# Moving the whole-value sums of the normalised hidden rows from GpSimd to the Vector engine, earlier in the residual phase, and starting the first FFN products on high parts alone

A Trainium2 kernel in raw Bass, reviewed for correctness before it was run.

## The reference

~~~python
import math
import jax, jax.numpy as jnp
from jax import lax
import numpy as np
D_MODEL = 1024
BATCH = 1
SEQ = 1024
DEPTH = 1
ATTN_HEADS = 8
ATTN_HEAD_DIM = 64
ATTN_V_DIM = 2 * ATTN_HEAD_DIM
ATTN_WIDTH = ATTN_HEADS * 2 * ATTN_HEAD_DIM
Q_BLOCK = 128
CONV_WIDTH = 512
CONV_K = 3
POOL_WINDOWS = (2, 4, 8, 16)
POOL_GROUP = 128
POOL_WIDTH = POOL_GROUP * len(POOL_WINDOWS)
N_BRANCH = 3
D_FF = -(-8 * D_MODEL // (3 * 256)) * 256
EPS = 1e-6
OFF_Q = 0
OFF_K = OFF_Q + ATTN_WIDTH
OFF_V = OFF_K + ATTN_WIDTH
OFF_CB = OFF_V + ATTN_WIDTH
OFF_CC = OFF_CB + CONV_WIDTH
OFF_CH = OFF_CC + CONV_WIDTH
OFF_POOL = OFF_CH + CONV_WIDTH
OFF_GATE = OFF_POOL + POOL_WIDTH
IN_COLS = OFF_GATE + N_BRANCH * D_MODEL
kernel_name = "hybrid_diffattn_conv_pool_gated"
def rms_norm(x, g):
    xf = x.astype(jnp.float32)
    y = xf * lax.rsqrt(jnp.mean(xf * xf, axis=-1, keepdims=True) + EPS)
    return (y * g.astype(jnp.float32)).astype(x.dtype)
def diff_attention(q, k, v, lam, subln_g, lambda_init):
    b, s = q.shape[0], q.shape[1]
    nb = s // Q_BLOCK
    scale = ATTN_HEAD_DIM ** -0.5
    qb = (q * scale).reshape(b, nb, Q_BLOCK, ATTN_HEADS, 2, ATTN_HEAD_DIM)
    qb = qb.transpose(1, 0, 3, 4, 2, 5)
    kt = k.transpose(0, 2, 3, 1, 4)
    vt = v.transpose(0, 2, 1, 3)
    k_pos = jnp.arange(s)
    def block(args):
        q_blk, i = args
        q_pos = i * Q_BLOCK + jnp.arange(Q_BLOCK)
        sc = jnp.einsum('bhcqd,bhckd->bhcqk', q_blk, kt).astype(jnp.float32)
        causal = k_pos[None, :] <= q_pos[:, None]
        sc = jnp.where(causal, sc, -jnp.inf)
        p = jax.nn.softmax(sc, axis=-1)
        p_diff = p[:, :, 0] - lam * p[:, :, 1]
        return jnp.einsum('bhqk,bhkv->bhqv', p_diff.astype(vt.dtype), vt)
    o = lax.map(block, (qb, jnp.arange(nb)))
    o = rms_norm(o, subln_g) * (1.0 - lambda_init)
    return o.transpose(1, 0, 3, 2, 4).reshape(b, s, ATTN_HEADS * ATTN_V_DIM)
def short_conv(u, w):
    s = u.shape[1]
    up = jnp.pad(u, ((0, 0), (CONV_K - 1, 0), (0, 0)))
    return sum(up[:, j:j + s] * w[j] for j in range(CONV_K))
def multiscale_pool(u, pool_w, pool_scale):
    s = u.shape[1]
    uf = u.astype(jnp.float32)
    cs = jnp.cumsum(uf, axis=1)
    t = jnp.arange(1, s + 1, dtype=jnp.float32)[None, :, None]
    outs = []
    for gi, w in enumerate(POOL_WINDOWS):
        sl = slice(gi * POOL_GROUP, (gi + 1) * POOL_GROUP)
        cg = cs[..., sl]
        prev = jnp.pad(cg, ((0, 0), (w, 0), (0, 0)))[:, :s]
        mean = (cg - prev) / jnp.minimum(t, float(w))
        d = (mean - uf[..., sl]).astype(u.dtype)
        outs.append(jnp.einsum('bsc,cd->bsd', d, pool_w[gi]))
    return jnp.concatenate(outs, axis=-1) * pool_scale
def setup_inputs(seed: int = 0) -> dict:
    key = jax.random.key(seed)
    ks = jax.random.split(key, 24)
    f32 = jnp.float32
    nrm = lambda k, shape, fan_in: jax.random.normal(k, shape, f32) * fan_in ** -0.5
    gain = lambda k, shape: 1.0 + 0.02 * jax.random.normal(k, shape, f32)
    L, D = DEPTH, D_MODEL
    return {
        "x": jax.random.normal(ks[0], (BATCH, SEQ, D), f32),
        "g_pre_mix": gain(ks[1], (L, D)),
        "w_in": nrm(ks[2], (L, D, IN_COLS), D),
        "b_gate": 0.02 * jax.random.normal(ks[3], (L, N_BRANCH * D), f32),
        "lambda_q1": 0.1 * jax.random.normal(ks[4], (L, ATTN_HEAD_DIM), f32),
        "lambda_k1": 0.1 * jax.random.normal(ks[5], (L, ATTN_HEAD_DIM), f32),
        "lambda_q2": 0.1 * jax.random.normal(ks[6], (L, ATTN_HEAD_DIM), f32),
        "lambda_k2": 0.1 * jax.random.normal(ks[7], (L, ATTN_HEAD_DIM), f32),
        "subln_g": gain(ks[8], (L, ATTN_V_DIM)),
        "w_attn_proj": nrm(ks[9], (L, ATTN_WIDTH, D), ATTN_WIDTH),
        "conv_w": nrm(ks[10], (L, CONV_K, CONV_WIDTH), CONV_K),
        "w_conv_proj": nrm(ks[11], (L, CONV_WIDTH, D), CONV_WIDTH),
        "pool_w": nrm(ks[12], (L, len(POOL_WINDOWS), POOL_GROUP, POOL_GROUP), POOL_GROUP),
        "pool_scale": 1.0 + 0.1 * jax.random.normal(ks[13], (L, POOL_WIDTH), f32),
        "w_pool_proj": nrm(ks[14], (L, POOL_WIDTH, D), POOL_WIDTH),
        "w_out": nrm(ks[15], (L, D, D), D),
        "g_post_mix": gain(ks[16], (L, D)),
        "g_pre_ffn": gain(ks[17], (L, D)),
        "w_gate_up": nrm(ks[18], (L, D, 2 * D_FF), D),
        "w_down": nrm(ks[19], (L, D_FF, D), D_FF),
        "g_post_ffn": gain(ks[20], (L, D)),
    }
def reference(x, g_pre_mix, w_in, b_gate, lambda_q1, lambda_k1, lambda_q2, lambda_k2,
              subln_g, w_attn_proj, conv_w, w_conv_proj, pool_w, pool_scale, w_pool_proj,
              w_out, g_post_mix, g_pre_ffn, w_gate_up, w_down, g_post_ffn):
    b, s, d = x.shape
    for l in range(DEPTH):
        xn = rms_norm(x, g_pre_mix[l])
        z = jnp.einsum('bsd,dc->bsc', xn, w_in[l])
        q = z[..., OFF_Q:OFF_K].reshape(b, s, ATTN_HEADS, 2, ATTN_HEAD_DIM)
        k = z[..., OFF_K:OFF_V].reshape(b, s, ATTN_HEADS, 2, ATTN_HEAD_DIM)
        v = z[..., OFF_V:OFF_CB].reshape(b, s, ATTN_HEADS, ATTN_V_DIM)
        lambda_init = 0.8 - 0.6 * math.exp(-0.3 * l)
        lam = (jnp.exp(jnp.sum(lambda_q1[l].astype(jnp.float32) * lambda_k1[l].astype(jnp.float32)))
               - jnp.exp(jnp.sum(lambda_q2[l].astype(jnp.float32) * lambda_k2[l].astype(jnp.float32)))
               + lambda_init)
        y_attn = diff_attention(q, k, v, lam, subln_g[l], lambda_init)
        gb = z[..., OFF_CB:OFF_CC]
        gc = z[..., OFF_CC:OFF_CH]
        hc = z[..., OFF_CH:OFF_POOL]
        y_conv = gb * short_conv(gc * hc, conv_w[l])
        y_pool = multiscale_pool(z[..., OFF_POOL:OFF_GATE], pool_w[l], pool_scale[l])
        gates = jax.nn.sigmoid(z[..., OFF_GATE:] + b_gate[l]).reshape(b, s, N_BRANCH, d)
        merged = (gates[:, :, 0] * jnp.einsum('bsc,cd->bsd', y_attn, w_attn_proj[l])
                  + gates[:, :, 1] * jnp.einsum('bsc,cd->bsd', y_conv, w_conv_proj[l])
                  + gates[:, :, 2] * jnp.einsum('bsc,cd->bsd', y_pool, w_pool_proj[l]))
        mix = jnp.einsum('bsd,de->bse', merged, w_out[l])
        x = x + rms_norm(mix, g_post_mix[l])
        hn = rms_norm(x, g_pre_ffn[l])
        gu = jnp.einsum('bsd,df->bsf', hn, w_gate_up[l])
        hf = jax.nn.silu(gu[..., :D_FF]) * gu[..., D_FF:]
        ff = jnp.einsum('bsf,fd->bsd', hf, w_down[l])
        x = x + rms_norm(ff, g_post_ffn[l])
    return x
_drawn_inputs = setup_inputs
def setup_inputs(seed=0):
    import zlib
    import numpy as np
    out = dict(_drawn_inputs(seed))
    spreads = {}
    factors = {'b_gate': 8.0,
     'lambda_k1': 4.161,
     'lambda_q2': 4.429,
     'subln_g': 6.254,
     'g_post_mix': 3.472,
     'g_pre_ffn': 3.462,
     'g_post_ffn': 18.538,
     'pool_scale': 2.692}
    for name, (base, spread) in spreads.items():
        noise = np.random.default_rng([zlib.crc32(name.encode()), seed]).standard_normal(out[name].shape)
        drawn = base * np.exp(spread * noise) if base else spread * noise
        out[name] = __import__('jax').numpy.asarray(drawn.astype(out[name].dtype))
    for name, factor in factors.items():
        out[name] = (out[name] * factor).astype(out[name].dtype)
    return out
~~~

## The kernel before

This version passed the check below.

Parts that the change does not touch are left out, as marked.

~~~python
import math
from contextlib import ExitStack, contextmanager
import concourse.bass as bass
from concourse import mybir
F32 = mybir.dt.float32
F32R = mybir.dt.float32r
ALU = mybir.AluOpType
ACT = mybir.ActivationFunctionType
AX_X = mybir.AxisListType.X
P = 128
HALF = 512
EPS = 1e-6
HIGHEST = 3.0e38
MASKED = -1e30
WINDOWS = (2, 4, 8, 16)
HH, LL = 0, 1
PASSES = ((HH, HH), (HH, LL), (LL, HH))
class Count:
    def __init__(self):
        self.first, self.step, self.turn = 0, 0, 0
    def at(self, plus=0):
        v = self.first + plus
# ... lines 23 to 31 left out
@contextmanager
def turns(eng, n, advance):
    before = {c: c.first for c in advance}
    with eng.Fori(0, n) as turn:
# ... lines 36 to 48 left out
def build(nc, x, g_pre_mix, w_in, b_gate, lambda_q1, lambda_k1, lambda_q2, lambda_k2, subln_g,
          w_attn_proj, conv_w, w_conv_proj, pool_w, pool_scale, w_pool_proj, w_out, g_post_mix,
          g_pre_ffn, w_gate_up, w_down, g_post_ffn, out):
    _, S, D = x.shape
    HD = lambda_q1.shape[1]
    HV = 2 * HD
    HEADS = w_attn_proj.shape[1] // HV
    CW = conv_w.shape[2]
    CT = CW // P
    KT = D // P
    TT = S // P
    FF = w_down.shape[1]
    FT = FF // P
    FC = FT // 2
    LAMBDA_INIT = 0.8 - 0.6 * math.exp(-0.3 * 0)
    assert S == D == 2 * HALF and KT == TT == HEADS == 8 and HV == P and CT == len(WINDOWS) == 4 and FC == 11
    OFF_Q, OFF_K, OFF_V = 0, D, 2 * D
    OFF_CB = 3 * D
    OFF_CC, OFF_CH, OFF_POOL = OFF_CB + CW, OFF_CB + 2 * CW, OFF_CB + 3 * CW
    OFF_GATE = OFF_POOL + len(WINDOWS) * P
    G_TAIL = 2 * TT + 8
    G_ATTN = G_TAIL + 4
    G_CONV = G_ATTN + 2 * KT + 2 * 4
    G_POOL = G_CONV + 2 * KT
    G_FFN = G_POOL + 2 * KT + 2 * TT
    GROUPS = G_FFN + 4
    ctx = ExitStack()
    with ctx:
        def sem(name):
            return ctx.enter_context(nc.semaphore(name))
        BASE = 16512
# ... lines 80 to 82 left out
        RF = R2 + 65536
        RRAW = RF + 32768
        RRING = RRAW + 8192
        RT = RRING + 16384
        RM = RT + 4096
        RC = RM + 4 * 4096 + 32
# ... lines 89 to 98 left out
        S_AT = {3: R2, 2: R2 + 16384, 1: R2 + 32768, 4: R2 + 49152}
# ... lines 100 to 124 left out
        X_SLOTS = {"T3": RRAW, "B11": RRAW + 4096, "B21": RRING, "T2": RRING + 4096, "T4": RRING + 8192,
# ... lines 126 to 142 left out
        gates_raw = at("gates_raw", [P, 2, S], F32, R2 + 16384)
        y_row = at("y_row", [P, 2, HV], F32, RF + 28672)
        junk_o = at("junk_o", [P, HV], F32, RF + 28672 + 1024)
        u_lo = at("u_lo", [P, HV], F32, RF + 28672 + 1536)
        u_row = at("u_row", [P, 2, HV], F32, RF + 28672 + 2048)
        merged = at("merged", [P, KT, S], F32, RF)
        T_SLOTS = ("T3", "B11", "B21", "T2", "T4", "B22", "T1")
        t_op = {name: at(f"t_op_{name}", [P, 2, 4, P], F32R, RF + 4096 * j if j < 6 else RT)
                for j, name in enumerate(T_SLOTS)}
        pair = [at(f"pair{b}", [P, KT, 2 * P], F32, (RF + 24576, RRAW)[b]) for b in range(2)]
        b1_copy = at("b1_copy", [P, HALF], F32, RRING)
        a1_copy = at("a1_copy", [P, HALF], F32, RRING + 2048)
        a2_copy = at("a2_copy", [P, HALF], F32, RRING + 4096)
        up_sum = at("up_sum", [P, HALF], F32, RRING + 6144)
        hf_out = at("hf_out", [P, 2, S], F32, RRING + 8192)
        raw_first = at("raw_first", [P, KT // 2, 1024], F32, RM)
        raw_last = at("raw_last", [P, KT // 4, 1024], F32, RRING)
        raw = at("raw", [P, 2, 1024], F32, RRAW)
        ring = at("ring", [P, 2, 2, 1024], F32R, RRING)
# ... lines 162 to 196 left out
        ps = ctx.enter_context(nc.psum_tensor("ps", [P, 8, 512], F32))
        TB = (4, 5)
        U_BANK, PROJ_BANK = 6, 7
# ... lines 200 to 208 left out
        v_dram = nc.dram_tensor("v_scratch", (2, S, D), F32).ap()
        y_dram = nc.dram_tensor("y_scratch", (HEADS, P, 2 * S), F32).ap()
        x1_dram = nc.dram_tensor("x1_scratch", (S, D), F32).ap()
        gate_dram = nc.dram_tensor("gate_scratch", (3 * D, S), F32).ap()
        conv_dram = nc.dram_tensor("conv_scratch", (CW, S), F32).ap()
        u_dram = nc.dram_tensor("u_scratch", (4 * P, S), F32).ap()
        s_dram = nc.dram_tensor("s_scratch", (7, FC * P, HALF), F32).ap()
# ... lines 216 to 260 left out
        gate_landed = [sem(f"gate_landed{i}") for i in range(3)]
        late_landed = [sem(f"late_landed{i}") for i in range(6)]
        u_landed = sem("u_landed")
        s_summed, s_hi, s_lo = sem("s_summed"), sem("s_hi"), sem("s_lo")
        pair_landed = [sem(f"pair_landed{b}") for b in range(2)]
        t_summed, t_hi, t_lo = sem("t_summed"), sem("t_hi"), sem("t_lo")
        products_done, copied, combined = sem("products_done"), sem("copied"), sem("combined")
        last_gate_read = sem("last_gate_read")
        silu_ready, hidden_ready = sem("silu_ready"), sem("hidden_ready")
        hn_wholes = sem("hn_wholes")
        hf_stored = [sem(f"hf_stored{i}") for i in range(4)]
        s_made = sem("s_made")
        wd_landed = {("B11", 0): (first_landed[0], 32), ("B11", 1): (first_landed[1], 32),
                     ("B11", 2): (first_landed[2], 32), ("B21", 0): (first_landed[3], 32),
                     ("B21", 1): (first_landed[4], 32), ("B21", 2): (first_landed[5], 32),
                     ("B12", 0): (first_landed[6], 32), ("B12", 1): (first_landed[7], 48),
                     ("B22", 0): (first_landed[7], 48), ("B12", 2): (x_pair_landed[0], 160),
                     ("B22", 1): (x_pair_landed[0], 160), ("B22", 2): (x_pair_landed[1], 144)}
        d_landed = [sem(f"d_landed{i}") for i in range(6)]
# ... lines 280 to 285 left out
        C_ORDER = [((0, 0), (0, 1), (1, 0), (1, 1))] * (KT // 2 - 1) + [((0, 0), (1, 0), (0, 1), (1, 1))]
        QUADS = 2 * FC - 1
        BANKS = ((4, 5, 6), (7, 0, 1))
        T_AT = {"T3": 1, "B11": 2, "B21": 3, "T2": 4, "T4": 5, "T1": 6, "B22": 7}
        def after(first, name):
            if first:
                return {"P7": 1, "P1": 2, "P2": 3, "P6": 4, "P4": 5, "P5": 6}[name]
            return {"P7": 1, "P1": 2, "P3 before": 3, "P2": 4, "P6": 5, "P4": 6, "P5": 7}[name]
        def corner(tile, name):
            k, c = int(name[1]) - 1, int(name[2]) - 1
            return tile[:, 4 * k:4 * k + 4, P * c:P * (c + 1)]
        XQ = [("G", OFF_GATE + 6 * P, 6 * P)]
# ... lines 298 to 302 left out
        NQ = len(XQ)
        X_QUAD_BANKS = (BANKS[1], BANKS[0])
# ... lines 305 to 320 left out
        DOWN = (("A11", "B11"), ("A12", "B21"), ("S2", "T2"), ("S1", "T1"), ("S4", "B22"), ("S3", "T3"), ("A22", "T4"))
        STEPS = 7 * FC
        X_BANKS, Y_BANKS = (2, 3, 4, 5), (6, 7, 0, 1)
        DOWN_BANKS = (X_BANKS, Y_BANKS, X_BANKS, X_BANKS, X_BANKS, Y_BANKS, Y_BANKS)
        LAST_QUAD = 7 * (QUADS - 1) - 1
        MAJOR = 4
        S_ROW = {name: j for j, (name, _) in enumerate(DOWN)}
        A_PART = {"A11": 0, "A12": 2, "A22": 3}
# ... lines 329 to 338 left out
        WD_GROUPS = {("B11", 0): (0, 4, grid[:, LL, 0:4, 1]), ("B11", 1): (4, 8, grid[:, HH, 0:4, 1]),
# ... lines 340 to 346 left out
        T_SUMS = [(14 + c, "T1", c) for c in range(FC)] + [(19 + c, "T2", c) for c in range(FC)]
        T_SUMS = sorted(T_SUMS, key=lambda made: made[0])
        T_SUMS += [(33 + c, "T3", c) for c in range(FC)] + [(44 + c, "T4", c) for c in range(FC)]
        T_NTH = {(name, c): j + 1 for j, (_, name, c) in enumerate(T_SUMS)}
# ... lines 351 to 364 left out
        def _(sp):
# ... lines 366 to 395 left out
            for q, (kind, col, _) in enumerate(XQ):
                if q < 2:
                    for b in range(2):
                        sp.wait_ge(v_landed[b], 32 * HEADS // 2)
                    sp.wait_ge(tr_free[0], TT + HEADS * TT)
                    sp.wait_ge(tr_free[1], TT + HEADS * (TT + TT // 2))
                else:
                    sp.wait_ge(xt_lo, 7 * (q - 1))
# ... lines 404 to 423 left out
                load(tile_of(w_out, P * j))
            load(tile_of(w_gate_up, 0))
            load(tile_of(w_gate_up, P))
            quad = Count()
            def load_pair(b, first, col):
                if not first:
                    wait_apart(sp, sp_passed, t_lo, quad.at(-1) * 7)
                sp.dma_start(pair[b][:, :, :], tile_of(w_gate_up, col, 2 * P)).then_inc(pair_landed[b], 16)
                quad.next()
            sp.wait_ge(m_lo, TT)
            load_pair(0, True, 2 * P)
            sp.wait_ge(w_lo, n.at())
            load_pair(1, True, FF)
            load_pair(1, False, 2 * P + FF)
            with turns(sp, FC - 2, {quad: 2}) as it:
                load_pair(0, False, it * (2 * P) + 4 * P)
                load_pair(1, False, it * (2 * P) + (4 * P + FF))
            def load_wd(name, j):
                c0, c1, dst = WD_GROUPS[name, j]
                rows = w_down[0].rearrange("(c f p) d -> f p c d", f=2, p=P)[int(name[1]) - 1]
                cols = slice(HALF * (int(name[2]) - 1), HALF * int(name[2]))
                sp.dma_start(dst, rows[:, c0:c1, cols]).then_inc(wd_landed[name, j][0], 16)
            def load_s(g):
# ... lines 447 to 454 left out
                sp.dma_start(s_piece(g), src).then_inc(d_landed[g % 6], 16)
            sp.wait_ge(groups_done, GROUPS)
            sp.wait_ge(t_lo, 7 * (QUADS - 1))
            load_wd("B11", 0)
            for g in range(4):
                load_s(g)
            load_wd("B11", 1)
            sp.wait_ge(products_done, LAST_QUAD + 1)
            load_s(4)
            load_s(5)
            sp.wait_ge(products_done, LAST_QUAD + 2)
            load_wd("B11", 2)
            load_wd("B21", 0)
            sp.wait_ge(products_done, LAST_QUAD + 4)
            load_wd("B21", 1)
            load_wd("B21", 2)
            sp.wait_ge(products_done, LAST_QUAD + 6)
            load_s(6)
            load_s(7)
# ... lines 474 to 480 left out
            load_s(11)
            sp.wait_ge(products_done, 7 * QUADS)
            load_wd("B22", 1)
            load_s(12)
# ... lines 485 to 497 left out
        def _(pool):
# ... lines 499 to 571 left out
            def store_y(par, h):
                pool.wait_ge(tr_free[1], heads_out.at(1) * (TT + TT // 2) + TT)
                pool.dma_start(y_dram[bass.ds(h, 1)].rearrange("a p c -> (a p) c"),
                               y_out[:, par].rearrange("p s t -> p (s t)").bitcast(F32)).then_inc(y_stored[par], 16)
                heads_out.next()
            def head(par, h, first=False, last=False):
                for i in range(TT):
                    if not (first and i < 2):
# ... lines 580 to 661 left out
            load_gate(1)
            pool.wait_ge(groups_done, G_ATTN)
            for b in range(4):
                pool.wait_ge(stage_stored[b], 16 * quads_of("GU", NQ))
# ... lines 666 to 671 left out
            for n in range(3, 18):
                gate_used(n - 3)
                load_gate(n)
            pool.wait_ge(groups_done, G_POOL)
            for j in range(6):
                pool.dma_start(late_gate[:, j, :], gate_dram[P * (18 + j):P * (19 + j), :])\
# ... lines 678 to 685 left out
            tile = Count()
            def residual(b, i, last=False):
                wait_apart(pool, pool_passed, squared, tile.at(TT + 1))
                rstd_of(b, 1)
                pool.wait_ge(x1_ready, tile.at(1))
                pool.dma_start(x1_dram[bass.ds(i * P, P), :], x1[:, b, :]).then_inc(x1_stored[b], 16)
                wait_apart(pool, pool_passed, x1_squared, tile.at(1))
                rstd_of(b, 2)
                if not last:
                    pool.wait_ge(x1_stored[b], tile.rounds(2, 2) * 16)
                    pool.wait_ge(hn_rows, tile.at(1))
                    pool.dma_start(x1[:, b, :], x_h[bass.ds((i + 2) * P, P), :]).then_inc(x_landed[b], 16)
                tile.next()
            with turns(pool, (TT - 2) // 2, {tile: 2, step: 4}) as it:
                residual(0, it * 2)
                residual(1, it * 2 + 1)
            residual(0, TT - 2, last=True)
            residual(1, TT - 1, last=True)
            pool.wait_ge(groups_done, G_FFN)
            for kept, half in ((4, 0), (1, 1)):
                pool.wait_ge(tr_free[0], TT + HEADS * TT + TT * (half + 1) // 2)
                pool.wait_ge(tr_free[1], TT + HEADS * (TT + TT // 2) + TT * (half + 1) // 2)
                pool.tensor_tensor(s_raw[kept][:, HH], hn[:, HH, 4:8, HALF * half:HALF * (half + 1)].bitcast(F32),
                                   hn[:, LL, 4:8, HALF * half:HALF * (half + 1)].bitcast(F32), ALU.add)\
                    .then_inc(hn_wholes, 1)
            hidden, made_n = Count(), Count()
            def store_chunk(c):
                rows = bass.ds(c * P, P)
                def store_a(name, nth):
                    k, half = int(name[2]) - 1, int(name[1]) - 1
                    wait_apart(pool, pool_passed, hidden_ready, hidden.at(nth))
                    pool.dma_start(s_dram[S_ROW[name], rows, :], hidden_part(k, half))\
                        .then_inc(hf_stored[A_PART[name]], 16)
                def store_s(name, nth):
# ... lines 720 to 761 left out
        def _(act):
# ... lines 763 to 810 left out
            for i in range(TT):
# ... lines 812 to 820 left out
                for half in range(2):
                    act.wait_ge(groups_done, g.at(1))
                    for a in range(2):
                        wait_for(act, v_stored[2 * a + half], 16 * i)
                    copy(v_out[:, HH, half, :], ps[:, g.slot(4), :]).then_inc(v_high, 1)
                    g.next()
            t, heads_out = Count(), Count()
            def proj_hi_of(par, which, half, first=False):
                act.wait_ge(proj_done, p.at(1))
                copy((kt, qt)[which][:, par, HH, HALF * half:HALF * (half + 1)], ps[:, proj_bank(first, half), :],
# ... lines 831 to 836 left out
            def first_gates():
                act.wait_ge(diff_ready, HEADS * TT)
                act.wait_ge(small_landed, 16 * 5)
                act.wait_ge(proj_lo, p.at())
# ... lines 841 to 843 left out
            def sigmoid_half(dst, bias_col):
                wait_apart(act, act_passed, groups_done, g.at(1))
                act.activation(dst, ps[:, g.slot(4), :], ACT.Sigmoid, bias=bias_col)\
                    .then_inc(evacuated[g.slot(4)], 1)
# ... lines 848 to 873 left out
            def y_hi(par, i):
# ... lines 875 to 877 left out
                transposed_hi(1, y_out[:, par, HH, P * i:P * (i + 1)].rearrange("p (k t) -> p k t", t=P), 1)
            def step_of(par, i, lag=0, first=False, last=False):
                if lag < 2 and not (first and i < 1):
                    wait_for(act, pv_done, t.at(-2))
# ... lines 882 to 1252 left out
        def _(dve):
# ... lines 1254 to 1530 left out
            dve.wait_ge(x_pair_landed[0], 16)
            dve.wait_ge(y_stored[1], 16 * HEADS // 2)
            x_sum("T3", 0)
            x_sum("T2", 0)
# ... lines 1535 to 1562 left out
            def pool_d(c):
# ... lines 1564 to 1573 left out
                dve.scalar_tensor_tensor(d_raw[:, w:S], src[:, 16 + w:16 + S], 1.0 / w, u_pad[:, c, 16 + w:16 + S],
                                         ALU.mult, ALU.subtract).then_inc(d_ready, 1)
                dve.tensor_tensor(d_raw[:, 0:w], first_w[:, 0:w], u_pad[:, c, 16:16 + w], ALU.subtract)\
                    .then_inc(d_ready, 1)
# ... lines 1578 to 1588 left out
            for m in range(KT):
# ... lines 1590 to 1597 left out
                for half in range(2):
                    dve.wait_ge(groups_done, g.at(1))
                    s = slice(HALF * half, HALF * (half + 1))
                    dve.tensor_tensor(merged[:, m, s], gate[:, s], ps[:, g.slot(4), :], ALU.mult)\
# ... lines 1602 to 1608 left out
            def merged_lo(i):
                slot = r.slot(2)
                dve.wait_ge(m_hi, r.at(1 - m_first))
                lo(ring[:, slot, LL, :].rearrange("p (k t) -> p k t", t=P), merged[:, :, bass.ds(i * P, P)],
                   ring[:, slot, HH, :].rearrange("p (k t) -> p k t", t=P)).then_inc(m_lo, 1)
                r.next()
            for j in range(KT):
# ... lines 1616 to 1618 left out
                for turn, (m1, half) in enumerate(order):
# ... lines 1620 to 1625 left out
                    gate = gate_of(KT + 2 * j + m1)
                    dve.wait_ge(groups_done, g.at(1))
                    dve.tensor_tensor(gated[:, turn % 2, :], gate[:, s], ps[:, g.slot(4), :], ALU.mult)\
                        .then_inc(evacuated[g.slot(4)], 1)
# ... lines 1630 to 1635 left out
            def hn_lo(i):
                for b in range(2):
                    transposed_lo(b, lambda s: hn[:, s, 4 * b:4 * b + 4, bass.ds(i * P, P)])
            def hn_whole_rows(n):
                dve.wait_ge(tr_free[0], TT + HEADS * TT + n)
                dve.wait_ge(tr_free[1], TT + HEADS * (TT + TT // 2) + n)
            def residual(b, i, first=False, last=False):
                if not last:
                    merged_lo(i + 1)
                if last:
                    dve.wait_ge(groups_done, G_FFN)
                    hn_whole_rows(4)
                    whole(s_raw[2][:, LL], hn, 0, 0)
                if not first:
                    dve.wait_ge(tr_done[1], tile.at(tr_first))
                dve.wait_ge(rstd_ready, tile.at() * 2 + (TT + 1))
                for half in range(2):
                    s = slice(HALF * half, HALF * (half + 1))
                    dve.scalar_tensor_tensor(row[:, s], ps[:, g.slot(4), :], rstd[:, b, 1:2], g_post_mix_b[:, s],
                                             ALU.mult, ALU.mult).then_inc(evacuated[g.slot(4)], 1)
                    g.next()
                for half in range(2):
                    wait_evacuated(dve, g, half - 2)
                dve.wait_ge(x_landed[b], tile.rounds(2, TT) * 16)
                dve.tensor_tensor(x1[:, b, :], x1[:, b, :], row[:, :], ALU.add).then_inc(x1_ready, 1)
                if last:
                    split_next()
                if not first:
                    hn_lo(i - 1)
                dve.wait_ge(rstd_ready, tile.at() * 2 + (TT + 2))
                dve.wait_ge(x1_ready, tile.at(1))
                dve.scalar_tensor_tensor(row[:, :], x1[:, b, :], rstd[:, b, 2:3], g_pre_ffn_b[:, :],
                                         ALU.mult, ALU.mult).then_inc(hn_rows, 1)
                tile.next()
            tr_first = TT + HEADS * (TT + TT // 2)
            dve.wait_ge(g2_landed, 32)
            residual(0, 0, first=True)
            with turns(dve, (TT - 2) // 2, {r: 2, g: 4, tile: 2, trs: 4}) as it:
                residual(1, it * 2 + 1)
                residual(0, it * 2 + 2)
            split_next()
            residual(1, TT - 1, last=True)
            hn_whole_rows(TT - 1)
            whole(s_raw[1][:, LL, :, 0:HALF - P], hn, 0, 1, 0, HALF - P)
            hn_lo(TT - 1)
            pr, quad, chunk = Count(), Count(), Count()
            sums_n, t_n = Count(), Count()
            def t_sum(name, b):
                if name in ("T2", "T4"):
                    dve.wait_ge(t_summed, sums_n.at())
                in0, in1, op = {"T3": (corner(pair[b], "B22"), corner(pair[b], "B12"), ALU.subtract),
                                "T2": (t_raw["T3"][:, :, :], corner(pair[b], "B11"), ALU.add),
                                "T4": (corner(pair[b], "B21"), t_raw["T2"][:, :, :], ALU.subtract),
# ... lines 1689 to 1691 left out
            def t_lo_of(name, b):
                dve.wait_ge(t_hi, t_n.at(1))
                src = t_raw[name][:, :, :] if name in t_raw else corner(pair[b], name)
                lo(t_op[name][:, LL], src, t_op[name][:, HH]).then_inc(t_lo, 1)
                t_n.next()
            def combine(kind, c, half, bank, kept, n_copy, n_combined):
                dve.wait_ge(copied, quad.at() * 3 + n_copy)
                if kind == 0:
                    dve.wait_ge(s_stored[("S3", "S1", "S2")[n_combined - 1]], chunk.at() * 16 + 16)
                    dve.tensor_tensor(gated_part(c, half), ps[:, bank, :], kept[:, :], ALU.add).then_inc(combined, 1)
                    return
                wait_for(dve, hidden_ready, chunk.at() * 4 + (n_combined - 1))
                dve.tensor_tensor(up_sum[:, :], ps[:, bank, :], kept[:, :], ALU.add).then_inc(combined, 1)
                dve.wait_ge(combined, quad.at() * 3 + n_combined)
                if (c, half) != (0, 1):
                    wait_for(dve, hf_stored[2 * c + half], chunk.at() * 16)
                dve.wait_ge(silu_ready, chunk.at() * 3 + n_combined)
                dve.tensor_tensor(hidden_part(c, half), up_sum[:, :], gated_part(c, half), ALU.mult)\
                    .then_inc(hidden_ready, 1)
            def last_up(product):
                dve.wait_ge(products_done, product)
                dve.wait_ge(last_gate_read, chunk.at())
                wait_for(dve, hf_stored[2], chunk.at(-1) * 16)
# ... lines 1715 to 1725 left out
            def hidden_s4():
                hidden_sum("S4", hidden_part(1, 0), s_part("S2"), ALU.subtract, chunk.at() * 4, chunk.at() * 4 - 1)
            def ff_quad(kind, first=False, last=False):
                alpha, beta, gamma = BANKS[kind]
                t_lo_of("T1", kind)
                if not last:
                    dve.wait_ge(pair_landed[1 - kind], quad.rounds(2, 3) * 16)
                    t_sum("T3", 1 - kind)
                t_lo_of("B22", kind)
# ... lines 1735 to 1739 left out
                if last:
                    op_lo_of(0)
                    op_lo_of(1)
                dve.wait_ge(products_done, pr.at(after(first, "P2")))
                combine(kind, 0, 0, gamma, a1_copy, 2, 1)
                if not last:
# ... lines 1746 to 1749 left out
                    t_lo_of("T2", 1 - kind)
                dve.wait_ge(products_done, pr.at(after(first, "P4")))
                combine(kind, 0, 1, beta, a2_copy, 3, 2)
                if kind == 1:
# ... lines 1754 to 1757 left out
                if not last:
                    t_sum("T1", 1 - kind)
                    t_lo_of("T4", 1 - kind)
                dve.wait_ge(products_done, pr.at(after(first, "P5")))
                combine(kind, 1, 1, alpha, b1_copy, 1, 3)
                if kind == 1:
# ... lines 1764 to 1767 left out
            def op_lo_of(g):
# ... lines 1769 to 1771 left out
                dve.wait_ge(op_hi, 2 * g + 2)
                lo(d_op[:, g % 4, 3, :], wd_piece(t_name, c), d_op[:, g % 4, 2, :]).then_inc(op_lo, 1)
            def s_lo_of(kept, n_hi):
                dve.wait_ge(s_hi, n_hi)
                lo(s_op[kept][:, LL], s_raw[kept][:, LL], s_op[kept][:, HH]).then_inc(s_lo, 1)
            def s_sum(kept, in0, in1, op):
                dve.tensor_tensor(s_raw[kept][:, LL], in0, in1, op).then_inc(s_summed, 1)
            g.next(4)
            hn_whole_rows(TT)
            whole(s_raw[1][:, LL, :, HALF - P:HALF], hn, 0, 1, HALF - P, P)
            s_sum(3, s_raw[2][:, LL], s_raw[1][:, LL], ALU.subtract)
            dve.wait_ge(pair_landed[1], 16)
            for b in range(2):
                dve.wait_ge(x1_stored[b], 16 * TT // 2)
            t_sum("T3", 1)
            t_sum("T2", 1)
            s_lo_of(3, 1)
            t_lo_of("T3", 1)
            t_lo_of("B11", 1)
            dve.wait_ge(hn_wholes, 2)
            dve.wait_ge(s_summed, 1)
            s_sum(1, s_raw[1][:, LL], s_raw[1][:, HH], ALU.add)
            dve.wait_ge(s_summed, 2)
            s_sum(2, s_raw[1][:, LL], s_raw[2][:, LL], ALU.subtract)
            t_lo_of("B21", 1)
            t_lo_of("T2", 1)
            dve.wait_ge(s_summed, 3)
            s_sum(4, s_raw[4][:, HH], s_raw[2][:, LL], ALU.subtract)
            dve.wait_ge(s_summed, 4)
            s_lo_of(2, 3)
            t_sum("T4", 1)
            t_sum("T1", 1)
            t_lo_of("T4", 1)
            s_lo_of(1, 3)
            ff_quad(1, first=True)
            s_lo_of(4, 4)
            ff_quad(0)
            ff_quad(1)
            with turns(dve, FC - 3, {pr: 14, quad: 2, chunk: 1, sums_n: 8, t_n: 14}):
                for kind in range(2):
                    ff_quad(kind)
# ... lines 1813 to 1816 left out
            def t_sum_of(name, c):
                if name in ("T1", "T2"):
                    wd_wait(dve, "B12" if name == "T1" else "B22", c)
                if name == "T1":
                    wd_wait(dve, "B11", c)
                else:
                    dve.wait_ge(td_made, T_NTH["T1" if name == "T2" else "T2", c])
                in0, in1 = {"T1": (wd_piece("B12", c), wd_piece("B11", c)),
                            "T2": (wd_piece("B22", c), wd_piece("T1", c)),
                            "T3": (wd_piece("T2", c), wd_piece("B11", c)),
                            "T4": (wd_piece("B21", c), wd_piece("T2", c))}[name]
                dve.tensor_tensor(wd_piece(name, c), in0, in1, ALU.subtract).then_inc(td_made, 1)
            def down_add(product, tile0, col, i):
                wait = 4 * FC * product + 4 * (FC - 1) + i + 1 if product < 6 else 4 * (STEPS - MAJOR) + i + 1
                dve.wait_ge(down_done, wait)
                f = ff_sum[:, tile0 + i, HALF * col:HALF * (col + 1)]
                dve.tensor_tensor(f, f, ps[:, DOWN_BANKS[product][i], :], ALU.add).then_inc(down_added, 1)
            def finish(i):
                b = i % 2
# ... lines 1836 to 1838 left out
                row_i = ff_sum[:, i, :].rearrange("p (a c) -> p a c", a=2)
                dve.tensor_tensor(row_i, x1_tile(i), row_i, ALU.add).then_inc(out_ready, 1)
            def weighted(i, half, n_squared):
                dve.wait_ge(squared, n_squared)
# ... lines 1843 to 1845 left out
            def last_rows(i, parts=(0, 2)):
                dve.wait_ge(rstd_ready, 3 * TT + 8 + i + 1)
                for a, b in zip(parts, parts[1:]):
                    row_i = ff_sum[:, 4 + i, :].rearrange("p (a c) -> p a c", a=2)[:, a:b, :]
                    dve.scalar_tensor_tensor(row_i, row_i, rstd[:, i % 2, 3:4], x1_tile(4 + i)[:, a:b, :],
                                             ALU.mult, ALU.add).then_inc(out_ready, 1)
            for g in range(4, STEPS):
                if g == 2 * FC + 3:
# ... lines 1854 to 1882 left out
        def _(pe):
# ... lines 1884 to 1888 left out
            def group(operands, weights=None, midway=None, middle=None):
# ... lines 1890 to 1893 left out
                for i, (lhs, rhs) in enumerate(pairs):
# ... lines 1895 to 1898 left out
                    last = pe.matmul(ps[:, bank, :], lhs, rhs, start=i == 0, stop=i == len(pairs) - 1)
                last.then_inc(groups_done, 1)
                g.next()
            def transpose_rows(b, src, blocks=4):
                wait_for(pe, tr_free[b], tr[b].at())
                for k in range(blocks):
                    last = pe.transpose(ps[:, TB[b], P * k:P * (k + 1)], src[:, P * k:P * (k + 1)], ident[:, :])
# ... lines 1906 to 1923 left out
            def x_transposed(i):
                for b in range(2):
                    pe.wait_ge(rows_ready, b + 1 if i == 0 else i + 2)
                    transpose_rows(b, xs_tile[:, i % 2, HALF * b:HALF * (b + 1)])
            def spare(bank, count):
                for _ in range(count):
                    pe.transpose(ps[:, bank, 0:P], ident[:, :], ident[:, :])
# ... lines 1931 to 1938 left out
            for i in range(TT):
                pe.wait_ge(tr_free[0], i + 1)
                if i:
                    pe.wait_ge(tr_free[1], i + 1)
                for half in range(2):
                    midway, middle = None, None
                    if (i, half) == (0, 0):
                        midway = lambda: pe.wait_ge(tr_free[1], 1)
                    elif half == (i == 0) and i + 1 < TT:
                        midway, middle = lambda: x_transposed(i + 1), None
# ... lines 1949 to 1953 left out
            heads_v = Count()
            def proj_part(which, part, par, first=False, piece=(0, 4), fresh=False):
                half, k0 = part // 2, 4 * (part % 2)
                if part == 0 and piece[0] == 0:
# ... lines 1958 to 1998 left out
            def y_transposed(i):
                pe.wait_ge(y_ready, t.at(-3))
                transpose_rows(1, y_row[:, i % 2, :], 1)
            def step_of(par, i, first=False):
                if i == 0:
                    pe.wait_ge(proj_lo, p.at(-1))
# ... lines 2005 to 2037 left out
            r.next(2 * HEADS + 2)
            pe.wait_ge(exp_done, 2 * HEADS * TT)
            half_job(xn, 0, midway=lambda: diff_transposed(TT - 1), middle=2 * len(PASSES))
            weighted_values(1, TT - 2, (1, 1))
# ... lines 2042 to 2054 left out
            def x_sums(j):
                return lambda s, k: s_op[j][:, s, k, :]
            def x_product(bank, name, block, opens=False):
                for k in range(4):
                    for a, b in PASSES:
# ... lines 2060 to 2094 left out
            for b in range(2):
                pe.wait_ge(tr_free[b], tr[b].at())
            pe.wait_ge(proj_lo, p.at())
            pe.wait_ge(xs_lo, 1)
# ... lines 2099 to 2124 left out
            def mix():
                pe.wait_ge(m_lo, tile.at(1))
                slot = r.slot(2)
                for half in range(2):
# ... lines 2129 to 2132 left out
            def hn_transposed():
                pe.wait_ge(hn_rows, tile.at(-1))
                for b in range(2):
                    transpose_rows(b, row[:, HALF * b:HALF * (b + 1)])
# ... lines 2137 to 2152 left out
            for b in range(2):
                pe.wait_ge(tr_free[b], tr[b].at())
            gate_or_up(0, 1)
            gate_or_up(1, 1)
            r.next(2)
            pr, quad, chunk = Count(), Count(), Count()
            def a_block(half, kh):
                return lambda s, k: hn[:, s, 4 * kh + k, HALF * half:HALF * (half + 1)]
            def s_block(j):
                return lambda s, k: s_op[j][:, s, k, :]
            def product(bank, name, block, opens=False):
                for k in range(4):
                    for a, b in PASSES:
                        last = pe.matmul(ps[:, bank, :], t_op[name][:, a, k, :], block(b, k),
                                         start=opens and (k, a, b) == (0, HH, HH),
                                         stop=(k, a, b) == (3, LL, HH), skip_group_check=True)
                last.then_inc(products_done, 1)
            def third(alpha):
                pe.wait_ge(t_lo, quad.at() * 7)
                pe.wait_ge(combined, quad.at() * 3)
                product(alpha, "B22", s_block(4))
            def ff_quad(kind, first=False):
                alpha, beta, gamma = BANKS[kind]
                pe.wait_ge(t_lo, quad.at() * 7 + T_AT["T3"])
                product(beta, "T3", s_block(3), opens=True)
                pe.wait_ge(t_lo, quad.at() * 7 + T_AT["B11"])
                if kind == 0:
                    wait_for(pe, last_gate_read, chunk.at())
                else:
                    wait_for(pe, hidden_ready, chunk.at() * 4)
                product(alpha, "B11", a_block(0, 0), opens=True)
                if not first:
                    if first is None:
                        pe.wait_ge(s_lo, 4)
                    third(BANKS[1 - kind][0])
                pe.wait_ge(t_lo, quad.at() * 7 + T_AT["B21"])
                product(gamma, "B21", a_block(0, 1), opens=True)
                pe.wait_ge(t_lo, quad.at() * 7 + T_AT["T2"])
                if first:
                    pe.wait_ge(s_lo, 2)
                pe.wait_ge(copied, quad.at() * 3 + 2)
                product(alpha, "T2", s_block(2))
                pe.wait_ge(t_lo, quad.at() * 7 + T_AT["T4"])
                product(beta, "T4", a_block(1, 1))
                pe.wait_ge(t_lo, quad.at() * 7 + T_AT["T1"])
                if first:
                    pe.wait_ge(s_lo, 3)
                pe.wait_ge(copied, quad.at() * 3 + 3)
                product(alpha, "T1", s_block(1))
                quad.next()
                if kind == 1:
                    chunk.next()
            assert g.slot(4) == 0
            pe.wait_ge(s_lo, 1)
            for j in range(2):
                wait_evacuated(pe, g, j - 4)
            ff_quad(1, first=True)
            for j in (2, 3):
                wait_evacuated(pe, g, j - 4)
            ff_quad(0, first=None)
            ff_quad(1)
            with turns(pe, FC - 2, {quad: 2, chunk: 1}):
                for kind in range(2):
# ... lines 2216 to 2249 left out
_INS = ["x", "g_pre_mix", "w_in", "b_gate", "lambda_q1", "lambda_k1", "lambda_q2", "lambda_k2", "subln_g",
        "w_attn_proj", "conv_w", "w_conv_proj", "pool_w", "pool_scale", "w_pool_proj", "w_out", "g_post_mix",
        "g_pre_ffn", "w_gate_up", "w_down", "g_post_ffn"]
def kernel(**inputs):
# ... lines 2254 to 2259 left out
    for name in _INS:
        a = _np.ascontiguousarray(inputs[name])
        arrays[f"in_{name}_dram"] = a
        args.append(nc.dram_tensor(f"in_{name}_dram", a.shape, _mybir.dt.from_np(a.dtype), kind="ExternalInput").ap())
    shape = arrays["in_x_dram"].shape
    args.append(nc.dram_tensor("out_0_dram", shape, _mybir.dt.float32, kind="ExternalOutput").ap())
# ... lines 2266 to 2269 left out
~~~

## The change

The change takes the recombination of `hn` (high part plus low part) off GpSimd and spreads it over the Vector engine's last two residual tiles and the code after them. Two new buffers, `w00` and `w10`, hold part of it in the `merged` area, which is free by then. The Vector residual loop is unrolled so that the sums can sit at chosen tiles, and the first load of `pair[0]` moves behind the last use of `w10`. In the first FFN quad, `first_product` lets the Tensor engine run the terms that need only the high part of an S operand before its low part exists.

~~~diff
--- before.py
+++ after.py
@@ -148,8 +148,10 @@
         merged = at("merged", [P, KT, S], F32, RF)
         T_SLOTS = ("T3", "B11", "B21", "T2", "T4", "B22", "T1")
         t_op = {name: at(f"t_op_{name}", [P, 2, 4, P], F32R, RF + 4096 * j if j < 6 else RT)
                 for j, name in enumerate(T_SLOTS)}
+        w00 = at("w00", [P, 4, HALF], F32, RF + 16384)
+        w10 = at("w10", [P, 4, HALF], F32, RF + 24576)
         pair = [at(f"pair{b}", [P, KT, 2 * P], F32, (RF + 24576, RRAW)[b]) for b in range(2)]
         b1_copy = at("b1_copy", [P, HALF], F32, RRING)
         a1_copy = at("a1_copy", [P, HALF], F32, RRING + 2048)
         a2_copy = at("a2_copy", [P, HALF], F32, RRING + 4096)
@@ -266,9 +268,8 @@
         t_summed, t_hi, t_lo = sem("t_summed"), sem("t_hi"), sem("t_lo")
         products_done, copied, combined = sem("products_done"), sem("copied"), sem("combined")
         last_gate_read = sem("last_gate_read")
         silu_ready, hidden_ready = sem("silu_ready"), sem("hidden_ready")
-        hn_wholes = sem("hn_wholes")
         hf_stored = [sem(f"hf_stored{i}") for i in range(4)]
         s_made = sem("s_made")
         wd_landed = {("B11", 0): (first_landed[0], 32), ("B11", 1): (first_landed[1], 32),
                      ("B11", 2): (first_landed[2], 32), ("B21", 0): (first_landed[3], 32),
@@ -429,12 +430,12 @@
                 if not first:
                     wait_apart(sp, sp_passed, t_lo, quad.at(-1) * 7)
                 sp.dma_start(pair[b][:, :, :], tile_of(w_gate_up, col, 2 * P)).then_inc(pair_landed[b], 16)
                 quad.next()
-            sp.wait_ge(m_lo, TT)
-            load_pair(0, True, 2 * P)
             sp.wait_ge(w_lo, n.at())
             load_pair(1, True, FF)
+            sp.wait_ge(s_summed, 4)
+            load_pair(0, True, 2 * P)
             load_pair(1, False, 2 * P + FF)
             with turns(sp, FC - 2, {quad: 2}) as it:
                 load_pair(0, False, it * (2 * P) + 4 * P)
                 load_pair(1, False, it * (2 * P) + (4 * P + FF))
@@ -700,15 +701,8 @@
                 residual(0, it * 2)
                 residual(1, it * 2 + 1)
             residual(0, TT - 2, last=True)
             residual(1, TT - 1, last=True)
-            pool.wait_ge(groups_done, G_FFN)
-            for kept, half in ((4, 0), (1, 1)):
-                pool.wait_ge(tr_free[0], TT + HEADS * TT + TT * (half + 1) // 2)
-                pool.wait_ge(tr_free[1], TT + HEADS * (TT + TT // 2) + TT * (half + 1) // 2)
-                pool.tensor_tensor(s_raw[kept][:, HH], hn[:, HH, 4:8, HALF * half:HALF * (half + 1)].bitcast(F32),
-                                   hn[:, LL, 4:8, HALF * half:HALF * (half + 1)].bitcast(F32), ALU.add)\
-                    .then_inc(hn_wholes, 1)
             hidden, made_n = Count(), Count()
             def store_chunk(c):
                 rows = bass.ds(c * P, P)
                 def store_a(name, nth):
@@ -1641,12 +1635,16 @@
                 dve.wait_ge(tr_free[1], TT + HEADS * (TT + TT // 2) + n)
             def residual(b, i, first=False, last=False):
                 if not last:
                     merged_lo(i + 1)
+                if i == TT - 2:
+                    hn_whole_rows(4)
+                    whole(w00[:, :, :], hn, 0, 0)
                 if last:
+                    whole(w10[:, :, :], hn, 1, 0)
                     dve.wait_ge(groups_done, G_FFN)
-                    hn_whole_rows(4)
-                    whole(s_raw[2][:, LL], hn, 0, 0)
+                    hn_whole_rows(6)
+                    whole(s_raw[1][:, LL, :, 0:2 * P], hn, 0, 1, 0, 2 * P)
                 if not first:
                     dve.wait_ge(tr_done[1], tile.at(tr_first))
                 dve.wait_ge(rstd_ready, tile.at() * 2 + (TT + 1))
                 for half in range(2):
@@ -1669,15 +1667,16 @@
                 tile.next()
             tr_first = TT + HEADS * (TT + TT // 2)
             dve.wait_ge(g2_landed, 32)
             residual(0, 0, first=True)
-            with turns(dve, (TT - 2) // 2, {r: 2, g: 4, tile: 2, trs: 4}) as it:
+            for it in range((TT - 2) // 2):
                 residual(1, it * 2 + 1)
                 residual(0, it * 2 + 2)
             split_next()
             residual(1, TT - 1, last=True)
             hn_whole_rows(TT - 1)
-            whole(s_raw[1][:, LL, :, 0:HALF - P], hn, 0, 1, 0, HALF - P)
+            whole(s_raw[1][:, LL, :, 2 * P:3 * P], hn, 0, 1, 2 * P, P)
+            whole(s_raw[1][:, HH, :, 0:3 * P], hn, 1, 1, 0, 3 * P)
             hn_lo(TT - 1)
             pr, quad, chunk = Count(), Count(), Count()
             sums_n, t_n = Count(), Count()
             def t_sum(name, b):
@@ -1777,31 +1776,31 @@
             def s_sum(kept, in0, in1, op):
                 dve.tensor_tensor(s_raw[kept][:, LL], in0, in1, op).then_inc(s_summed, 1)
             g.next(4)
             hn_whole_rows(TT)
-            whole(s_raw[1][:, LL, :, HALF - P:HALF], hn, 0, 1, HALF - P, P)
-            s_sum(3, s_raw[2][:, LL], s_raw[1][:, LL], ALU.subtract)
+            whole(s_raw[1][:, LL, :, 3 * P:HALF], hn, 0, 1, 3 * P, P)
+            s_sum(3, w00[:, :, :], s_raw[1][:, LL], ALU.subtract)
             dve.wait_ge(pair_landed[1], 16)
             for b in range(2):
                 dve.wait_ge(x1_stored[b], 16 * TT // 2)
             t_sum("T3", 1)
+            whole(s_raw[1][:, HH, :, 3 * P:HALF], hn, 1, 1, 3 * P, P)
             t_sum("T2", 1)
+            t_sum("T4", 1)
             s_lo_of(3, 1)
             t_lo_of("T3", 1)
             t_lo_of("B11", 1)
-            dve.wait_ge(hn_wholes, 2)
             dve.wait_ge(s_summed, 1)
             s_sum(1, s_raw[1][:, LL], s_raw[1][:, HH], ALU.add)
             dve.wait_ge(s_summed, 2)
-            s_sum(2, s_raw[1][:, LL], s_raw[2][:, LL], ALU.subtract)
+            s_sum(2, s_raw[1][:, LL], w00[:, :, :], ALU.subtract)
             t_lo_of("B21", 1)
             t_lo_of("T2", 1)
+            t_sum("T1", 1)
             dve.wait_ge(s_summed, 3)
-            s_sum(4, s_raw[4][:, HH], s_raw[2][:, LL], ALU.subtract)
+            s_sum(4, w10[:, :, :], s_raw[2][:, LL], ALU.subtract)
             dve.wait_ge(s_summed, 4)
             s_lo_of(2, 3)
-            t_sum("T4", 1)
-            t_sum("T1", 1)
             t_lo_of("T4", 1)
             s_lo_of(1, 3)
             ff_quad(1, first=True)
             s_lo_of(4, 4)
@@ -2166,16 +2165,31 @@
                         last = pe.matmul(ps[:, bank, :], t_op[name][:, a, k, :], block(b, k),
                                          start=opens and (k, a, b) == (0, HH, HH),
                                          stop=(k, a, b) == (3, LL, HH), skip_group_check=True)
                 last.then_inc(products_done, 1)
+            def first_product(bank, name, j, n_hi, n_lo, opens=False):
+                block = s_block(j)
+                pe.wait_ge(s_hi, n_hi)
+                for k in range(4):
+                    for a in (HH, LL):
+                        pe.matmul(ps[:, bank, :], t_op[name][:, a, k, :], block(HH, k),
+                                  start=opens and (k, a) == (0, HH), stop=False, skip_group_check=True)
+                pe.wait_ge(s_lo, n_lo)
+                for k in range(4):
+                    last = pe.matmul(ps[:, bank, :], t_op[name][:, HH, k, :], block(LL, k),
+                                     start=False, stop=k == 3, skip_group_check=True)
+                last.then_inc(products_done, 1)
             def third(alpha):
                 pe.wait_ge(t_lo, quad.at() * 7)
                 pe.wait_ge(combined, quad.at() * 3)
                 product(alpha, "B22", s_block(4))
             def ff_quad(kind, first=False):
                 alpha, beta, gamma = BANKS[kind]
                 pe.wait_ge(t_lo, quad.at() * 7 + T_AT["T3"])
-                product(beta, "T3", s_block(3), opens=True)
+                if first:
+                    first_product(beta, "T3", 3, 1, 1, opens=True)
+                else:
+                    product(beta, "T3", s_block(3), opens=True)
                 pe.wait_ge(t_lo, quad.at() * 7 + T_AT["B11"])
                 if kind == 0:
                     wait_for(pe, last_gate_read, chunk.at())
                 else:
@@ -2187,24 +2201,25 @@
                     third(BANKS[1 - kind][0])
                 pe.wait_ge(t_lo, quad.at() * 7 + T_AT["B21"])
                 product(gamma, "B21", a_block(0, 1), opens=True)
                 pe.wait_ge(t_lo, quad.at() * 7 + T_AT["T2"])
+                pe.wait_ge(copied, quad.at() * 3 + 2)
                 if first:
-                    pe.wait_ge(s_lo, 2)
-                pe.wait_ge(copied, quad.at() * 3 + 2)
-                product(alpha, "T2", s_block(2))
+                    first_product(alpha, "T2", 2, 3, 2)
+                else:
+                    product(alpha, "T2", s_block(2))
                 pe.wait_ge(t_lo, quad.at() * 7 + T_AT["T4"])
                 product(beta, "T4", a_block(1, 1))
                 pe.wait_ge(t_lo, quad.at() * 7 + T_AT["T1"])
+                pe.wait_ge(copied, quad.at() * 3 + 3)
                 if first:
-                    pe.wait_ge(s_lo, 3)
-                pe.wait_ge(copied, quad.at() * 3 + 3)
-                product(alpha, "T1", s_block(1))
+                    first_product(alpha, "T1", 1, 2, 3)
+                else:
+                    product(alpha, "T1", s_block(1))
                 quad.next()
                 if kind == 1:
                     chunk.next()
             assert g.slot(4) == 0
-            pe.wait_ge(s_lo, 1)
             for j in range(2):
                 wait_evacuated(pe, g, j - 4)
             ff_quad(1, first=True)
             for j in (2, 3):
~~~

## The check

The check is the build for the chip, then a run in the instruction-level simulator with its race detector on. The run must end, and the outputs must be finite and agree with the reference within bounds. The ways it can end:

A. it passes
B. a data race: two accesses to the same memory (SBUF, PSUM or DRAM) that nothing orders, a PSUM bank conflict among them
C. a semaphore race: a wait that different increments can meet, or an increment or clear that is not ordered with a wait and can change what the wait sees
D. deadlock or hang: instructions wait on each other for ever, whether the build finds the cycle, the simulator stops, or the run times out
E. NaN or inf turns up in an output or on the way
F. wrong values: finite, but they differ from the reference by more than the check allows
G. a read of memory that was never written or still holds another tile's data, or an access out of bounds
H. the build refuses the kernel: no space, an operand or instruction that the hardware rules do not allow, or a check of the builder such as low-precision accumulation
I. the chip stops the program with an error

## The review, before the run

**Algebra and indices.** The operands are unchanged: `w00` = A11, `w10` = A12, `s_raw[1][:, LL]` = A21 and `s_raw[1][:, HH]` = A22. S3 = A11−A21, S1 = A21+A22, S2 = S1−A11 and S4 = A12−S2 all still hold. A21 is filled in columns 0:2P, 2P:3P and 3P:HALF, and A22 in 0:3P and 3P:HALF. Nothing is left unwritten.

**Row readiness.** At the start of `residual(0, 6)`, `hn_lo(0..4)` has been issued, so `hn_whole_rows(4)` can be met. At the start of tile 7, `hn_lo(5)` has been issued, so 6 can be met. Seven and eight are waited for after `hn_lo(6)` and `hn_lo(7)`. No wait is circular.

**Unrolled loop.** Each trip makes 2 `r`, 4 `g` and 2 `tile` steps, and by its two `hn_lo` calls 4 `trs` steps. These match the old `turns` dictionary, and tiles 1 to 6 are all covered.

**PE.** `first_product` issues (HH,HH), (LL,HH) and then (HH,LL), the same three passes with one stop, and one start only where `opens` is set. By `s_sum` order, `s_hi` is S3=1, S1=2, S2=3. `s_lo` is S3=1, S2=2, S1=3. The arguments (1,1), (3,2) and (2,3) agree. PE reads `s_op[j][:, HH]` while DVE writes `[:, LL]`, so the two are disjoint.

**`w10` (RF+24576..32768) against `pair[0]`.** `sp.wait_ge(s_summed, 4)` follows the only reader, `s_sum(4, w10...)`. The third `load_pair` still sees `quad.at(-1) == 1`. No DVE step up to `s_sum(4)` needs `pair[0]`, so there is no cycle.

**`w10` against `merged`.** It is written at the start of tile 7. Tile 6 ended with waits on later DVE work (`x1_ready`), so `merged_lo(7)` is complete.

**R2.** `s_raw[1]` is first written after `dve.wait_ge(groups_done, G_FFN)`. The A22 tail is followed by `t_sum("T2")` and `t_sum("T4")`; T4's wait on `t_summed` 2 orders it before `s_sum(1)`.

**`w00` (RF+16384..24576) against `t_op["T4"]` and `t_op["B22"]`.** `t_sum("T4", 1)` now comes before `s_sum(2, ..., w00)`. ACT must therefore not write T4's high part before `s_summed` 3. The hidden ACT order probably puts S2's high part first, because PE needs T2·S2 before T4. This is likely safe but not shown.

**`w00` against `merged`: least trusted.** `merged[:, m, :]` takes 4096 bytes per m, so `w00` is `merged[:, 4:6, :]`. In `residual(0, TT - 2)` the code calls `merged_lo(7)`, whose `lo` reads `merged[:, :, bass.ds(7 * P, P)]`, including columns 896:1024 of blocks 4 and 5. Next come `hn_whole_rows(4)` and `whole(w00[:, :, :], hn, 0, 0)`, which overwrites those bytes.

The ACT reader is ordered through `m_hi`. The DVE reader is not: the `tr_free` values waited for come from tile 3, and nothing on DVE waits for `m_lo` to reach `TT`. The old first writer of this area after `merged` was behind such ordering, and the removed `sp.wait_ge(m_lo, TT)` guarded the neighbouring `pair[0]`.

Both instructions are on DVE, so the outcome depends on whether the detector takes program order as ordering a read before a later write. The rest of the kernel suggests it does not:
- `combine` waits on `hidden_ready` only so that `up_sum` can be overwritten after its DVE reader.
- `dve.wait_ge(s_summed, 1)` before `s_sum(1)` can be meant only for `s_sum(3)`'s read of `s_raw[1][:, LL]`, though the wait on `t_summed` in `t_sum("T2", 1)` already covers that read.
- `dve.wait_ge(s_summed, 4)` before `s_lo_of(2, 3)` protects only `s_sum(4)`'s read.

The Trainium skill's VectorE page says the drain between Vector operations is no visibility fence, though its measurements are of read-after-write. The adjacent `whole` then `s_sum(3)` also passed before. That implies either a wait inside `whole` after its instruction, which would not help here, or tolerance of same-engine pairs, which would clear this suspicion. The values would be right either way.

Chances: A 37%, B 51%, C 2%, D 4%, E 1%, F 2%, G 1%, H 1%, I 1%.

Forecast: B

## The result

The version failed with a data race.

~~~text
RaceCondition: Single-core race (core 0)
WRITE(w00_121) without proper synchronization with prior op READ(merged_113) which is DVE instruction #1298, but this WRITE is only synchronized with DVE instructions through #1294.
Prior Instruction I-7196 : DVE TensorTensor wait:S[m_hi]>=8 out=[dt.float32r@ring_133_set+3072:[[4096, 128], [1, 1024]]] in=[dt.float32@merged_113_set+896:[[8192, 128], [1024, 8], [1, 128]], dt.float32@ring_133_set+2048:[[4096, 128], [1, 1024]]] op=AluOpType.subtract  update:S[m_lo]++1
Current Instruction I-7199 : DVE TensorTensor wait:S[tr_free1]>=108 out=[dt.float32@w00_121_set:[[2048, 128], [1, 2048]]] in=[dt.float32@hn_81_set:[[16384, 128], [1024, 4], [1, 512]], dt.float32@hn_81_set+8192:[[16384, 128], [1024, 4], [1, 512]]] op=AluOpType.add  update:S[dve_step]++1
~~~

## The repair

A later version passed the same check. Against the failing version:

~~~diff
--- before.py
+++ after.py
@@ -1631,18 +1631,19 @@
                 for b in range(2):
                     transposed_lo(b, lambda s: hn[:, s, 4 * b:4 * b + 4, bass.ds(i * P, P)])
             def hn_whole_rows(n):
                 dve.wait_ge(tr_free[0], TT + HEADS * TT + n)
                 dve.wait_ge(tr_free[1], TT + HEADS * (TT + TT // 2) + n)
             def residual(b, i, first=False, last=False):
                 if not last:
                     merged_lo(i + 1)
                 if i == TT - 2:
+                    dve.wait_ge(m_lo, TT)
                     hn_whole_rows(4)
                     whole(w00[:, :, :], hn, 0, 0)
                 if last:
                     whole(w10[:, :, :], hn, 1, 0)
                     dve.wait_ge(groups_done, G_FFN)
                     hn_whole_rows(6)
                     whole(s_raw[1][:, LL, :, 0:2 * P], hn, 0, 1, 0, 2 * P)
                 if not first:
                     dve.wait_ge(tr_done[1], tile.at(tr_first))
~~~

## Why

The fault is a write over the `merged` buffer while its last read, by an earlier Vector instruction, has no completion wait behind it.

`merged` starts at `RF` and holds `[P, KT, S]` in fp32, so each block `m` takes 4096 bytes per partition. The new `w00 = at("w00", [P, 4, HALF], F32, RF + 16384)` takes 8192 bytes, which is exactly blocks 4 and 5.

`residual(0, it * 2 + 2)` with `it` equal to 2 is tile 6. Its first act is `merged_lo(i + 1)`, that is `merged_lo(7)`. That `lo` reads `merged[:, :, bass.ds(i * P, P)]`, which is columns 896 to 1023 of all eight blocks. The tool prints the same operand: offset 896, with a step of 1024 taken 8 times. Because `i == TT - 2`, the code then waits in `hn_whole_rows(4)` and runs `whole(w00[:, :, :], hn, 0, 0)`. The printed wait fits: `TT + HEADS * (TT + TT // 2) + 4` is 8 + 96 + 4 = 108, as in `S[tr_free1]>=108`.

No wait between the two covers that read. The `tr_free` waits need only rows 0 to 3, whose `hn_lo` calls come before tile 6. `S[m_hi]>=8` is a wait of the reader itself, and it covers ACT's work, not DVE's read. The only completion signal of the read is `m_lo`, and no printed DVE line waits for it before the write.

The tool says that the write is synchronized with DVE instructions through #1294 and that the read is #1298. This fits the code of tile 5. The last DVE completion waited for there is `dve.wait_ge(x1_ready, tile.at(1))`, after the `x1` addition. After that addition come two `transposed_lo` steps, the `row` product and then `merged_lo(7)`. If each `transposed_lo` is one instruction, the addition is #1294 and the read is #1298. The body of `transposed_lo` is left out, so this count is an inference.

The old `sp.wait_ge(m_lo, TT)`, now removed, sat on the SP queue before `load_pair(0, True, 2 * P)`. It protected the DMA into `pair[0]` and ordered no DVE step of the residual tiles.

The repair is one line, `dve.wait_ge(m_lo, TT)`, placed before `hn_whole_rows(4)`. The last `m_lo` increment is made by `merged_lo(7)` on completion, so the wait covers the read the tool names. It cannot block: `merged_lo(7)` stands earlier on the same queue. The old SP wait for `TT` also shows that the count reaches 8. The line supplies a real order between read and write, so it cures the fault rather than hiding it.

The same wait stands before `whole(w10[:, :, :], hn, 1, 0)` in program order and so covers blocks 6 and 7 too. Every other line of the change stayed as it was, and the repaired version passed. So the reuse of the `w00` bytes by `t_op["T4"]` and `t_op["B22"]`, the moved `pair[0]` load and `first_product` raised no fault in this check.

## On a chip

The evidence does not settle whether this pair would do harm on a chip. The Trainium skill's VectorE page measures stale data only for a read after an unwaited write on the same engine; nothing shown measures a later Vector write overtaking an earlier Vector read. The missing order itself is real in the code.

## The review in hindsight

The review forecast B and named the cause. It located `w00` as `merged[:, 4:6, :]`, named the `merged_lo(7)` read and the `whole(w00[:, :, :], hn, 0, 0)` write, and found that "nothing on DVE waits for `m_lo` to reach `TT`".

The deciding step was to ask whether the detector accepts program order within one engine, and to answer from waits already in the kernel. The `hidden_ready` wait before `up_sum` and the `s_summed` waits were taken as signs that a Vector write after a Vector read needs a wait.

Two points were weaker. "The values would be right either way" was stated without a line or page to support it. The `whole` then `s_sum(3)` pair was left as a possible sign of tolerance. The tool's text shows that `whole` increments `dve_step`, which fits the review's other reading, a wait inside `whole`, though no such wait is printed.

## What to carry to other kernels

When a new buffer is laid over an old one, list the last readers and writers of every overlapped byte, and look in the new writer's stream for waits that cannot be met until those accesses have completed. Do this even when reader and writer sit on the same engine, because this detector did not accept program order between a Vector read and a later Vector write. A wait on another queue does not cover the reader unless the new writer in turn waits for something that follows it, and a wait that older results of the same engine can meet does not cover it either.
